# A change to a kernel

A Trainium2 kernel in raw Bass. Each change is traced through the code before it is run; then its result is given, and at the end why.

## The inputs

From the reference program:

~~~python
D_MODEL = 1024
BATCH = 1
SEQ = 512
DEPTH = 2
CTX_LEN = 256
GRID_W = 64
N_EVEN = (DEPTH + 1) // 2
N_ODD = DEPTH // 2
EPS = 1e-6
D_FOURIER = D_MODEL // 2
N_FOURIER_GROUPS = 4
FOURIER_GROUP_DIM = D_FOURIER // N_FOURIER_GROUPS
D_HYENA = D_MODEL // 2
HYENA_EMB_DIM = 33
HYENA_BANDS = (HYENA_EMB_DIM - 1) // 2
HYENA_FILTER_WIDTH = 64
HYENA_TARGET = 1e-2
HYENA_FAST_DECAY_PCT = 0.3
HYENA_SLOW_DECAY_PCT = 1.5
HYENA_MIN_DECAY = math.log(HYENA_TARGET) / HYENA_FAST_DECAY_PCT
HYENA_MAX_DECAY = math.log(HYENA_TARGET) / HYENA_SLOW_DECAY_PCT
MLA_HEADS = 16
Q_LORA_RANK = 256
KV_LORA_RANK = 128
QK_NOPE_DIM = 64
QK_ROPE_DIM = 32
V_HEAD_DIM = 64
QK_HEAD_DIM = QK_NOPE_DIM + QK_ROPE_DIM
ROPE_THETA = 10000.0
Q_BLOCK = 128
D_FF = 2816
N_MEM = 256
DA_HEADS = 4
DA_HEAD_DIM = 64
DA_V_DIM = 2 * DA_HEAD_DIM
DA_WIDTH = DA_HEADS * DA_V_DIM
HG_HEADS = 4
HG_DK = 128
HG_DV = 128
HG_WIDTH = HG_HEADS * HG_DV
HG_CHUNK = 64
HG_MIN_FORGET = 1e-20
MX_HEADS = 4
CONV_W = 3
def setup_inputs(seed=0):
    out = dict(first_inputs(seed))
    for name, value in second_inputs(seed + 1).items():
        if name != "x":
            out[name + "_2"] = value
    return out
def setup_inputs(seed=0):
    import zlib
    import numpy as np
    out = dict(_drawn_inputs(seed))
    spreads = {}
    factors = {'ctx': 3.252,
     'norm1': 7.996,
     'norm2': 33.733,
     'b_mod': 3.244,
     'ffn_conv_b': 64.0,
     'hy_conv_b': 8.0,
     'hy_filt_b1': 8.0,
     'hy_filt_b2': 8.0,
     'hy_filt_b3': 8.0,
     'hy_freq': 8.0,
     'mla_q_a_norm': 63.108,
     'mla_kv_a_norm': 64.0,
     'mla_q_norm': 58.258,
     'mla_k_norm': 64.0,
     'da_lambda_2': 3.129,
     'da_norm_g_2': 33.149,
     'hg_lb_fwd_2': 8.0,
     'hg_lb_bwd_2': 8.0,
     'hg_norm_g_2': 29.293,
     'conv_b_2': 6.651,
     'mem_2': 4.727,
     'w_mem_kv_2': 4.661}
    for name, (base, spread) in spreads.items():
        noise = np.random.default_rng([zlib.crc32(name.encode()), seed]).standard_normal(out[name].shape)
        drawn = base * np.exp(spread * noise) if base else spread * noise
        out[name] = __import__('jax').numpy.asarray(drawn.astype(out[name].dtype))
    for name, factor in factors.items():
        out[name] = (out[name] * factor).astype(out[name].dtype)
    return out
~~~

## The kernel

This version passes the check below. Parts that the changes do not touch are left out, as marked.

~~~python
import math
from contextlib import ExitStack
from functools import partial
import numpy as np
import concourse.bass as bass
from concourse import mybir
ALU = mybir.AluOpType
ACT = mybir.ActivationFunctionType
AX = mybir.AxisListType.X
F32 = mybir.dt.float32
F32R = mybir.dt.float32r
I32 = mybir.dt.int32
U8 = mybir.dt.uint8
D = 1024
S = 512
# ... lines 16 to 19 left out
LN_EPS = 1e-5
# ... lines 21 to 44 left out
    def up(self, *key):
        self.n += 1
        if key:
            assert Steps.counted or key not in self.value, key
            self.value[key] = self.n
        return self.sem, 1
    def at(self, *key):
        if not Steps.counted:
            return self.sem, self.value.get(key, 0)
        return self.sem, self.value[key]
    def now(self):
        return self.sem, self.n
# ... lines 57 to 67 left out
class Banks:
# ... lines 69 to 74 left out
    def take(self, *key):
        b = next(x for x in self.turn if x not in self.kept)
        self.turn.remove(b)
        self.turn.append(b)
        self.former[key], self.holder[b] = self.holder[b], key
        self.place[key] = b
        return b
# ... lines 82 to 89 left out
    def emptied(self, key, steps, *name):
        up = steps.up(*name)
        self.empty[key] = (steps.sem, steps.n)
        return up
    def free(self, *key):
        before = self.former[key]
        if before is None:
            return None, 0
        return self.empty[before] if Steps.counted else (None, 0)
# ... lines 99 to 106 left out
    def wait_ge(self, sem, value):
        if value > self.met.get(id(sem), 0):
            self.met[id(sem)] = value
            self.e.wait_ge(sem, value)
# ... lines 111 to 120 left out
        self.reciprocal, self.memset, self.copy_predicated = e.reciprocal, e.memset, e.copy_predicated
# ... lines 122 to 130 left out
class Ring:
# ... lines 132 to 137 left out
    def raw(self, src, n, parts=128):
# ... lines 139 to 142 left out
    def ask(self, upto):
        while self.asked < min(upto, len(self.splits)):
            src, n = self.splits[self.asked]
# ... lines 146 to 152 left out
        at = self.beside.setdefault(self.n, [])
        if name not in at:
            at.append(name)
    def ap(self, r):
        src, parts, n = self.order[r]
# ... lines 158 to 161 left out
        up = steps.up(*name)
# ... lines 163 to 169 left out
        self.last, self.kt = units[-1][0], units[-1][2]
# ... lines 171 to 175 left out
        for src, n, k0, k1 in srcs:
# ... lines 177 to 180 left out
    def rows(self, src, n0, n1, kt, per=8, k0=0, kind="n"):
# ... lines 182 to 197 left out
def program(nc, dr, out):
    ctx = ExitStack()
    with ctx:
# ... lines 201 to 204 left out
        X = sb("X", [128, 8, S])
# ... lines 206 to 213 left out
        ident = sb("ident", [128, 128])
        ones = sb("ones", [128, 128])
        masks = sb("masks", [128, 5 * 128], U8)
        T = sb("T", [128, NT, 512])
# ... lines 218 to 221 left out
        AR = nc.alloc_sbuf_tensor_at("AR", [128, ARENA], F32, offset=base)
# ... lines 223 to 225 left out
        PS = [ctx.enter_context(nc.psum_tensor(f"ps{i}", [128, 512], F32)) for i in range(8)]
        bank = Banks()
# ... lines 228 to 232 left out
        split, mod, nm, lin, filt, four = (works[x] for x in ("split", "mod", "norm", "lin", "filt", "four"))
# ... lines 234 to 238 left out
        def ps(*key):
            return PS[bank.place[key]]
        def col(name, i, parts=128):
            return pv[0:parts, PCOLS[name] + i:PCOLS[name] + i + 1]
# ... lines 243 to 304 left out
        def rest_to(pool, upto):
            while ring.rest <= min(upto, len(ring.splits) - 1):
# ... lines 307 to 311 left out
                pool.tensor_tensor(WL[:, p % SPLITS, 0:n], ring.ap(r), WH[:, p % SPLITS, 0:n],
                                   ALU.subtract).then_inc(*ring.frees(r, split.g, "low", p))
        def pair_pe(pe, L, ins, pair):
# ... lines 315 to 320 left out
            for k in range(pair[0].kt):
                c = slice(k * 128, k * 128 + 128)
                for g, streams, bs, p in opened:
# ... lines 324 to 326 left out
                    for i, (get, N, ready) in enumerate(streams):
                        o = PS[bs[i]][:, 0:N]
                        xh, xl = get(k)
                        if k == 0:
                            pe.wait_ge(*bank.free(L.name, g.key, i))
                        for done in ready(k):
                            pe.wait_ge(*done)
# ... lines 334 to 338 left out
        def unit_pe(pe, L, g, unit, streams, bs, order=None):
# ... lines 340 to 343 left out
            for k in order:
                c = slice((k - k0) * 128, (k - k0) * 128 + 128)
                high, low = WH[:, p % SPLITS, c], WL[:, p % SPLITS, c]
                first, last = k0 == 0 and k == order[0], k1 == g.kt and k == order[-1]
                for i, (get, N, ready) in enumerate(streams):
                    o = PS[bs[i]][:, 0:N]
                    xh, xl = get(k)
                    if first:
                        pe.wait_ge(*bank.free(L.name, g.key, i))
                    for done in ready(k):
                        pe.wait_ge(*done)
# ... lines 355 to 373 left out
        def token_tiles_pe(pe, L, g, ready):
            bs = [bank.take(L.name, g.key, t) for t in range(4)]
            bank.kept.update(bs)
            for p, k0, k1 in g.units:
                assert ring.next() == p
                pe.wait_ge(*split.g.at("low", p))
                for k in range(k0, k1):
                    c = slice((k - k0) * 512, (k - k0) * 512 + 512)
                    high, low = WH[:, p % SPLITS, c], WL[:, p % SPLITS, c]
                    for done in ready(k):
                        pe.wait_ge(*done)
                    xh, xl = hx(k)
                    for t in range(4):
                        tt = slice(t * 128, t * 128 + 128)
                        if k == 0:
                            pe.wait_ge(*bank.free(L.name, g.key, t))
# ... lines 390 to 402 left out
        def rows_pe(pe, c):
            b = bank.take("mod", c)
            pe.wait_ge(*bank.free("mod", c))
# ... lines 406 to 433 left out
        def adaln_pe(pe, chunks):
            def turned(c):
                b = bank.take("mod_t", c)
                pe.wait_ge(*bank.free("mod_t", c))
# ... lines 438 to 460 left out
        def some_pe(pe, c0, n):
            b = bank.take("mod_n", c0)
            pe.wait_ge(*bank.free("mod_n", c0))
# ... lines 464 to 468 left out
        def some_a(act, c0, n, waits=()):
            for done in waits:
                act.wait_ge(*done)
# ... lines 472 to 482 left out
        def first_sums_a(act, name, src, N, r):
            for k in range(8):
                if k >= 4:
                    act.wait_ge(*nm.v.at("first", name, k - 4 if k > 4 else 1))
                act.activation(T[:, 2 + k % 4 if k else r, 0:N], src(k), ACT.Square).then_inc(*nm.a.up("square", name, k))
        def first_sums_v(dve, name, N, r):
            dve.wait_ge(*nm.a.at("square", name, 0))
            for k in range(1, 8):
                dve.wait_ge(*nm.a.at("square", name, k))
                dve.wait_ge(*nm.v.now())
                dve.tensor_tensor(T[:, r, 0:N], T[:, r, 0:N], T[:, 2 + k % 4, 0:N], ALU.add).then_inc(
                    *nm.v.up("first", name, k))
        def first_sums_pe(pe, name, N, r):
            b = bank.take("sum", name)
# ... lines 497 to 510 stand in the diff
                total_pe(pe, name, 6 + s, N, T[:, 4 + (7 * len(sums) + s) % 2, 0:N], nm.a.at("square", name, 7))
        def gather_g(pool, name, k, acc, src, N, done):
            pool.wait_ge(*done)
            if k == 0:
                pool.tensor_copy(T[:, acc, 0:N], src).then_inc(*nm.g.up("add", name, k))
# ... lines 516 to 521 stand in the diff
                              ALU.add).then_inc(*bank.emptied(("sum", name), nm.v, "ms", name))
        def root_a(act, name, N, r):
            act.wait_ge(*nm.v.at("ms", name))
            act.activation(T[:, r, 0:N], T[:, r, 0:N], ACT.Sqrt).then_inc(*nm.a.up("root", name))
        def inverse_v(dve, name, N, r):
            dve.wait_ge(*nm.a.at("root", name))
            dve.reciprocal(T[:, r, 0:N], T[:, r, 0:N]).then_inc(*nm.v.up("inverse", name))
        class Stream:
            def __init__(self, name, src, N, gain, bias, parts, r=0):
                self.name, self.src, self.N, self.gain, self.bias, self.parts, self.r = name, src, N, gain, bias, parts, r
        def mod_streams(name, i, part, gains):
            res = []
            for s in range(2):
                res.append(Stream(name + "xc"[s], lambda k, s=s: xs[s][:, k, :], (S, SC)[s],
# ... lines 536 to 540 left out
        def in_pool(sts, k, s, inplace):
            return not inplace and (s == 1 if len(sts) == 2 else k % 2 == 1)
        def part_d(sts, j, k, s, inplace):
            return sts[s].src(k) if inplace else T[:, 2 + j % 4, 0:sts[s].N]
        def parts_v(dve, name, sts, inplace=False):
            items = part_items(sts)
            nst = len(sts)
            def low(j):
                k, s = items[j]
                if in_pool(sts, k, s, inplace):
                    return
                hi, lo = sts[s].parts(k)
                dve.wait_ge(*nm.a.at("high", name, j))
# ... lines 554 to 569 stand in the diff
                low(j)
        def parts_a(act, name, sts, inplace=False):
            items = part_items(sts)
            for j, (k, s) in enumerate(items):
                q, d = sts[s], part_d(sts, j, k, s, inplace)
                act.wait_ge(*nm.v.at("scaled", name, j))
                if in_pool(sts, k, s, inplace):
# ... lines 577 to 581 left out
            if inplace:
                for j, (k, s) in enumerate(items):
                    q, d = sts[s], part_d(sts, j, k, s, inplace)
                    act.wait_ge(*nm.v.at("low", name, j))
                    act.activation(d, d, ACT.Identity, bias=q.bias(k)).then_inc(*nm.a.up("kept", name, k))
        def parts_g(pool, name, sts):
            for j, (k, s) in enumerate(part_items(sts)):
                if in_pool(sts, k, s, False):
                    hi, lo = sts[s].parts(k)
                    pool.wait_ge(*nm.a.at("high", name, j))
                    pool.tensor_tensor(lo, part_d(sts, j, k, s, False), hi,
                                       ALU.subtract).then_inc(*nm.g.up("low", name, j))
        def parts_done(name, sts, s, inplace=False):
            return lambda k: [(nm.g if in_pool(sts, k, s, inplace) else nm.v).at("low", name, k * len(sts) + s)]
        def roots_v(dve, sts):
            for q in sts:
                root_v(dve, q.name, q.N, D, q.r, EPS)
            for q in sts:
                inverse_v(dve, q.name, q.N, q.r)
# ... lines 601 to 604 left out
        def norm_a(act, name, sts, c0, n):
            for q in sts:
                root_a(act, q.name, q.N, q.r)
            some_a(act, c0, n, [nm.pe.at("total", q.name) for q in sts])
            parts_a(act, name, sts)
        def ln_sums_a(act, q, n, done):
            act.wait_ge(*done)
            if n >= 2:
                act.wait_ge(*nm.g.at("add", q.name + "2", n - 2))
            act.activation(T[:, 4 + n % 2, :], X[:, n, :], ACT.Square).then_inc(*nm.a.up("square", q.name, n))
        def ln_sums_g(pool, q, n, done):
# ... lines 616 to 641 stand in the diff
            for s in range(nst):
                d = xs[s][:, n, :]
                dve.wait_ge(*split.pe.at("used", g.last))
                dve.scalar_tensor_tensor(d, ps(L.name, g.key, s)[:, 0:(S, SC)[s]],
                                         mods[layer][:, part * 8 + n, s:s + 1], d, ALU.mult, ALU.add).then_inc(
                    *bank.emptied((L.name, g.key, s), lin.v, "res", L.name, g.key, s))
        def residual_a(act, L, g, n, sums):
            for s, name in enumerate(sums):
# ... lines 650 to 653 left out
                act.activation(T[:, 4 + j % 2, 0:(S, SC)[s]], xs[s][:, n, :],
                               ACT.Square).then_inc(*nm.a.up("square", name, n))
        def residual_g(pool, n, sums):
            for s, name in enumerate(sums):
                if n == 7:
                    break
                N = (S, SC)[s]
                gather_g(pool, name, n, 6 + s, T[:, 4 + (n * len(sums) + s) % 2, 0:N], N, nm.a.at("square", name, n))
# ... lines 662 to 674 left out
        def conv_a(act, steps, name, dst, src, w1, b):
            act.activation(dst, src, ACT.Identity, scale=w1, bias=b).then_inc(*steps.up("conv", *name))
# ... lines 677 to 683 left out
        def sine_v(dve, name, dst, src, k, quarter):
            dve.wait_ge(*filt.v.now())
            dve.tensor_scalar(k, src, 1.0 / TWO_PI, 0.25 * quarter, ALU.mult, ALU.add).then_inc(*filt.v.up())
# ... lines 687 to 689 left out
            dve.tensor_scalar(k, k, MAGIC, None, ALU.subtract).then_inc(*filt.v.up())
            dve.wait_ge(*filt.v.now())
            dve.scalar_tensor_tensor(dst, k, -C1, src, ALU.mult, ALU.add).then_inc(*filt.v.up())
# ... lines 693 to 701 left out
        def filter_pe(pe):
            pe.wait_ge(*lds["z"])
            pe.wait_ge(*lds["fw"])
            for li in range(3):
                kp, before = (33, zin) if li == 0 else (64, zt)
                for h, (c0, c1) in enumerate(HALF):
# ... lines 708 to 710 left out
                    pe.wait_ge(*bank.free("filt", li, h))
# ... lines 712 to 716 left out
        def filter_v(dve):
# ... lines 718 to 732 left out
            dve.tensor_tensor(ang, sm[:, 76:80].unsqueeze(2).to_broadcast([128, 4, 8]),
                              sm[:, 68:76].unsqueeze(1).to_broadcast([128, 4, 8]), ALU.mult).then_inc(*filt.v.up())
# ... lines 735 to 800 left out
        def turn_u_pe(pe, s):
# ... lines 802 to 804 left out
            for kt in range(LT):
                b = bank.take("ut", s, kt)
                pe.wait_ge(*bank.free("ut", s, kt))
# ... lines 808 to 819 left out
        def tile_pe(pe, tb, s, kt):
            L, LT = LEN[s]
            for gp in range(2):
                b = bank.take("fa", s, kt, gp)
                pe.wait_ge(*bank.free("fa", s, kt, gp))
# ... lines 825 to 831 left out
            for d in range(2):
                b = bank.take("h", s, kt, d)
                pe.wait_ge(*bank.free("h", s, kt, d))
# ... lines 835 to 840 left out
        def tile_v(dve, s, kt):
# ... lines 842 to 866 left out
            dve.tensor_tensor(hm[s][:, kt, :], T[:, h, :], T[:, h + 1, :], ALU.subtract).then_inc(*hy.v.up("hm", s, kt))
# ... lines 868 to 888 left out
        def four_b_pe(pe, s):
# ... lines 890 to 892 left out
            for kt in range(LT):
# ... lines 894 to 899 left out
                for g in range(4):
                    pe.wait_ge(*bank.free("fb", s, g))
# ... lines 902 to 918 left out
        def four_b_v(dve, s):
            L, LT = LEN[s]
            H = L // 2
            for g in range(4):
# ... lines 923 to 926 left out
                dve.tensor_tensor(y[:, H:L], even, odd_half(s, g), ALU.subtract).then_inc(
                    *bank.emptied(("fb", s, g), four.v, "y", n))
        def sizes_pe(pe):
            b = bank.take("sizes")
            pe.wait_ge(*bank.free("sizes"))
# ... lines 932 to 937 left out
        def sizes_v(dve):
            dve.wait_ge(*hy.pe.at("sizes"))
            dve.reciprocal(sm[:, 192:200], ps("sizes")[:, 0:8]).then_inc(*bank.emptied(("sizes",), hy.v, "rn"))
        def dft_pe(pe, i, which, r):
            s, f = ORDER[i]
            L, LT = LEN[s]
            for j in range(2):
                x = 2 * which + j
                src = ut[s] if which else (hp, hm)[j][s]
# ... lines 947 to 1053 left out
        def idft_a(act, s):
            L = LEN[s][0]
            act.wait_ge(*hy.v.at("rn"))
            for c in range(4):
                act.wait_ge(*hy.pe.at("idft", s, c))
                act.wait_ge(*hy.pe.at("dft", 1 + s, 3, 0))
                act.activation(last_tile(s, c).rearrange("p (t e) -> p e t", e=2),
                               ps("idft", s, c)[:, 0:L].rearrange("p (e t) -> p e t", e=2), ACT.Identity,
                               scale=rn[:, s, c:c + 1]).then_inc(*bank.emptied(("idft", s, c), hy.a, "last", s, c))
# ... lines 1063 to 1363 left out
        def low_rank_a(act):
            for g in L_a.groups:
                cast_to(act, g.last + 2)
                act.wait_ge(*split.pe.at("used", g.last))
                gain = col("mla_q_a_norm", g.key) if g.key < 2 else col("mla_kv_a_norm", 0)
# ... lines 1369 to 1496 left out
        def heads_a(act, n):
# ... lines 1498 to 1509 left out
            for t in range(6):
                act.wait_ge(*mla.pe.at("kv", n, t))
                kv = ps("kv", n, t)[:, :].rearrange("p (h c) -> p h c", h=4)
                act.activation(ktok[:, t, :].rearrange("p (h c) -> p h c", h=4)[:, :, 0:64], kv[:, :, 0:64], ACT.Identity,
                               scale=rkv[:, t:t + 1]).then_inc(*mla.a.up())
                act.activation(VT[n % 2][:, t, :].rearrange("p (h c) -> p h c", h=4), kv[:, :, 64:128], ACT.Identity,
                               scale=rkv[:, t:t + 1]).then_inc(*bank.emptied(("kv", n, t), mla.a, "kv", n, t))
# ... lines 1517 to 1528 left out
            pool.tensor_tensor(squares_of(x), batch(x), batch(x), ALU.mult).then_inc(*mla.g.up("square", n, x))
# ... lines 1530 to 1606 left out
        def lat_scores_pe(pe, i):
# ... lines 1608 to 1610 left out
            for j, (c0, c1) in enumerate(CUTS):
                b = bank.take("ls", i, j)
                pe.wait_ge(*bank.free("ls", i, j))
                pe.matmul(PS[b][:, 0:c1 - c0], QT[n % 2][0:96, h, t * 128:t * 128 + 128], KT[n % 2][0:96, h, c0:c1], True,
                          True).then_inc(*att.pe.up("scores", i, j))
        def lat_max_v(dve, i):
            s8 = sums(i)
            if i >= 4:
                dve.wait_ge(*att.g.at("scaled", i - 4))
# ... lines 1620 to 1626 left out
        def lat_exp_a(act, i):
# ... lines 1628 to 1631 left out
            for j, (c0, c1) in enumerate(CUTS):
                act.activation(Pb[i % 3][:, c0:c1], ps("ls", i, j)[:, 0:c1 - c0], ACT.Exp, bias=s8[:, 2:3],
                               scale=factor(rq, i), accum_out=s8[:, 3 + j:4 + j]).then_inc(
                    *bank.emptied(("ls", i, j), att.a, "exp", i, j))
        def lat_sum_v(dve, i):
# ... lines 1637 to 1640 left out
            dve.reciprocal(s8[:, 5:6], s8[:, 5:6]).then_inc(*att.v.up("sum", i))
        def lat_scale_g(pool, i):
            pool.wait_ge(*att.v.at("sum", i))
            pool.wait_ge(*att.a.at("exp", i, 1))
            pool.tensor_tensor(Pb[i % 3], Pb[i % 3], sums(i)[:, 5:6].to_broadcast([128, 768]), ALU.mult).then_inc(
                *att.g.up("scaled", i))
        def lat_turn_pe(pe, i):
            for x in range(2):
                b = bank.take("lt", i, x)
                pe.wait_ge(*bank.free("lt", i, x))
                pe.wait_ge(*att.g.at("scaled", i))
# ... lines 1652 to 1664 left out
        def lat_values_pe(pe, v, part):
            n, q = v // 4, v // 2
            c0 = v % 2 * 256
            if part == 0 and v % 2 == 0:
                bank.hold("lv", q)
                pe.wait_ge(*bank.free("lv", q))
# ... lines 1671 to 1694 left out
        def lat_low_v(dve, k):
            dve.wait_ge(*trn.a.at("o", k))
            if k < 6:
                dve.tensor_tensor(mixed(k)[1], OT[:, k, :], mixed(k)[0], ALU.subtract).then_inc(*trn.v.up("o", k))
            else:
                dve.tensor_tensor(mixed(k)[1], ps("lv", k)[:, :], mixed(k)[0], ALU.subtract).then_inc(
# ... lines 1701 to 1782 left out
        def scores_pe(pe, A, i):
            for j, kap in enumerate(A.keys(i)):
                b = bank.take("s", A.name, i, j)
                pe.wait_ge(*bank.free("s", A.name, i, j))
                for done in A.ready:
                    pe.wait_ge(*done)
                pe.matmul(PS[b][:, 0:kap.shape[1]], A.q(i), kap, True, True).then_inc(*att.pe.up("scores", A.name, i, j))
        def exp_v(dve, A, i):
# ... lines 1791 to 1796 left out
            if n == 2:
                dve.tensor_scalar(s8[:, 2:3], s8[:, 0:1], s8[:, 1:2], -A.scale, ALU.max, ALU.mult).then_inc(
                    *att.v.up("max", A.name, i))
            else:
                dve.tensor_scalar(s8[:, 2:3], s8[:, 0:1], -A.scale, None, ALU.mult).then_inc(
                    *att.v.up("max", A.name, i))
        def exp_a(act, A, i):
# ... lines 1804 to 1807 left out
            for j, kap in enumerate(A.keys(i)):
                n = kap.shape[1]
                act.activation(A.P[:, i % 2, o:o + n], ps("s", A.name, i, j)[:, 0:n], ACT.Exp, bias=s8[:, 2:3],
                               scale=A.scale, accum_out=s8[:, 3 + j:4 + j]).then_inc(
                    *bank.emptied(("s", A.name, i, j), att.a, "exp", A.name, i, j))
                o += n
        def turn_pe(pe, A, i):
            for x in range(0, A.nk, 4):
                b = bank.take("t", A.name, i, x // 4)
                pe.wait_ge(*bank.free("t", A.name, i, x // 4))
# ... lines 1818 to 1836 left out
        def values_pe(pe, A, i):
            b = bank.take("v", A.name, i)
            pe.wait_ge(*bank.free("v", A.name, i))
# ... lines 1840 to 1846 left out
        def values_v(dve, A, i):
# ... lines 1848 to 1852 left out
            dve.reciprocal(s8[:, 5:6], s8[:, 3:4]).then_inc(*att.v.up())
# ... lines 1854 to 1857 left out
        def plus_v(dve, L, g, n, first, kept):
# ... lines 1859 to 1861 left out
            if first:
                dve.wait_ge(*nm.a.at("kept", kept, n))
                dve.scalar_tensor_tensor(X[:, n, :], X[:, n, :], ALPHA, o, ALU.mult, ALU.add).then_inc(*up)
            else:
                dve.tensor_tensor(X[:, n, :], X[:, n, :], o, ALU.add).then_inc(*up)
        def ln_stream(name, gname, bname, at):
            return Stream(name, lambda k: X[:, k, :], S, lambda k: col(gname, at + k), lambda k: col(bname, at + k), hx)
        def ln_v(dve, q):
# ... lines 1870 to 1876 stand in the diff
        MIX = (MIXD, MIXX, MIXH)
        qt, kt_, vt = buf(0, 4, 512), buf(2048, 4, 512), buf(4096, 4, 512)
        qT2, kT2 = buf(6144, 4, 512), buf(8192, 4, 512)
        scr2 = buf(10240, 512)
# ... lines 1881 to 1886 left out
        def tok_pe(pe, l, ready):
            for g in L_tok[l].groups:
                token_pe(pe, L_tok[l], g, ready)
            for h in range(4):
                for x, (src, dst) in enumerate(((qt, qT2), (kt_, kT2))):
                    b = bank.take("qk", l, h, x)
                    pe.wait_ge(*bank.free("qk", l, h, x))
                    pe.wait_ge(*da.v.at("rotated", l))
                    for t in range(4):
                        m = pe.transpose(PS[b][:, t * 128:t * 128 + 128], src[:, t, h * 128:h * 128 + 128], ident[:, :])
# ... lines 1897 to 1911 left out
        def tok_v(dve, l):
# ... lines 1913 to 1934 left out
            dve.tensor_tensor(sm[:, 78:79], sm[:, 77:78], sm[:, 76:77], ALU.subtract).then_inc(*da.v.up())
# ... lines 1936 to 1941 left out
        def da_pe(pe, l, stage, i):
            h, c = i // 4, (i % 4) * 128
            if stage == 0:
                for d in range(2):
                    b = bank.take("ds", l, i, d)
                    pe.wait_ge(*bank.free("ds", l, i, d))
# ... lines 1948 to 1951 left out
            elif stage == 3:
                b = bank.take("dt", l, i)
                pe.wait_ge(*bank.free("dt", l, i))
# ... lines 1955 to 1958 left out
            elif stage == 4:
                b = bank.take("dv", l, i)
                pe.wait_ge(*bank.free("dv", l, i))
# ... lines 1962 to 1966 left out
        def da_v(dve, l, stage, i):
# ... lines 1968 to 1974 left out
            elif stage == 2:
                dve.wait_ge(*da.a.at("exp", l, i, 1))
                dve.reciprocal(s8[:, 6:8], s8[:, 4:6]).then_inc(*da.v.up())
# ... lines 1978 to 1984 left out
        def da_a(act, l, stage, i):
            s8 = st[:, (i % 4) * 8:(i % 4) * 8 + 8]
            if stage == 1:
# ... lines 1988 to 1992 left out
                for d, Pc in ((0, P0), (1, P1)):
                    act.activation(Pc[:, i % 3, :], ps("ds", l, i, d)[:, :], ACT.Exp, bias=s8[:, 2 + d:3 + d], scale=0.125,
# ... lines 1995 to 2000 left out
                act.copy(PT2[:, i % 2, :], ps("dt", l, i)[:, :]).then_inc(
                    *bank.emptied(("dt", l, i), da.a, "flip", l, i))
            elif stage == 4:
                h = i // 4
# ... lines 2005 to 2012 stand in the diff
                r = ring.raw(dr["w_mk"][l][n], 1024)
                pe.wait_ge(*ring.landed(r))
# ... lines 2015 to 2023 stand in the diff
                    k = 2 * q + j
                    for t in range(2):
                        pe.wait_ge(*bank.free("mv", l, t))
                        m = pe.matmul(PS[bs[t]][:, :], CX[:, k, t * 128:t * 128 + 128],
                                      ring.ap(r)[:, j * 512:j * 512 + 512], k == 0, k == 7)
                m.then_inc(*ring.frees(r, mem.pe, "mv", l, q))
# ... lines 2030 to 2037 left out
        def mem_pe(pe, l, ready):
            if l == 0:
                mem_values_pe(pe, l)
                yield
            for g in L_mq[l].groups:
                linear_pe(pe, L_mq[l], lambda g: [(hx, S, ready)], groups=[g])
# ... lines 2044 to 2110 left out
        def totals(half, slot, h, odd):
            step = 2048 // half
            at = TOTS[half] + slot * step + h * (512 // half) + odd
            first = AR[:, at:at + 1]
            return first, step
        def other_halves(half, h, query):
            first, step = totals(half, 1 if query else 0, h, 1)
            return bass.AP(tensor=first.tensor, offset=first.offset,
                           ap=[first.ap[0], [2, 256 // half], [step - 1, 2], [0, half]])
        def bounds_v(dve, l):
            for d, name in enumerate(("hg_lb_fwd_2", "hg_lb_bwd_2")):
# ... lines 2122 to 2126 left out
                dve.tensor_tensor(e0, a[0], m, ALU.subtract).then_inc(*hg.v.up())
                dve.tensor_tensor(e1, a[1], m, ALU.subtract).then_inc(*hg.v.up("lb", l, d))
# ... lines 2129 to 2131 left out
                dve.reciprocal(m, m).then_inc(*hg.v.up())
# ... lines 2133 to 2142 left out
                dve.tensor_tensor(lb, lb, e0, ALU.subtract).then_inc(*hg.v.up())
# ... lines 2144 to 2165 left out
        def totals_v(dve, l, first, last):
            for n in range(first, last):
# ... lines 2168 to 2174 left out
                else:
                    src = AR[:, former:former + 2 * w].rearrange("p (x s) -> p x s", s=2)
                    dve.wait_ge(*hg.v.now())
                    dve.tensor_tensor(AR[:, at:at + w], src[:, :, 0], src[:, :, 1], ALU.mult).then_inc(*hg.v.up())
# ... lines 2179 to 2200 left out
        HV_TILES = (2, 2, 2, 2, 2, 2, 2, 1, 1)
        def units_at(l, at):
            first, last = sum(HV_TILES[:at]), sum(HV_TILES[:at + 1])
# ... lines 2204 to 2237 left out
        def equal_pe(pe, l, h):
            b = bank.take("eq", l, h)
            pe.wait_ge(*bank.free("eq", l, h))
# ... lines 2241 to 2249 left out
        def level_pe(pe, l, lev, h):
            half = 1 << lev
            b = bank.take("lev", l, lev, h)
            pe.wait_ge(*bank.free("lev", l, lev, h))
# ... lines 2254 to 2343 left out
        def far_pe(pe, l, h):
            for side in range(2):
                b = bank.take("far", l, h, side)
                pe.wait_ge(*bank.free("far", l, h, side))
# ... lines 2348 to 2365 left out
        def recur_out_pe(pe, l, h):
            b = bank.take("ho", l, h)
            pe.wait_ge(*bank.free("ho", l, h))
# ... lines 2369 to 2376 left out
        def recur_out_a(act, l, h):
            act.wait_ge(*hg.pe.at("out", l, h))
            act.activation(T[:, h, :], ps("ho", l, h)[:, :], ACT.Square).then_inc(*hg.a.up("squared", l, h))
# ... lines 2380 to 2399 left out
        def gain_v(dve, l, h):
# ... lines 2401 to 2403 left out
            dve.tensor_tensor(x3, x3, rows[:, g0:g0 + 128].unsqueeze(1).to_broadcast([128, 4, 128]), ALU.mult).then_inc(
# ... lines 2405 to 2407 left out
        def finish_v(dve, l, h):
# ... lines 2409 to 2413 left out
            dve.tensor_scalar(s, s, 1.0 / 128, EPS, ALU.mult, ALU.add).then_inc(*hg.v.up("ms", l, h))
            yield
            dve.wait_ge(*hg.a.at("root", l, h))
            dve.reciprocal(s, s).then_inc(*hg.v.up())
# ... lines 2418 to 2425 left out
        def finish_a(act, l, h):
            yield
            s = sizes_of(h)
            act.wait_ge(*hg.v.at("ms", l, h))
            act.activation(s, s, ACT.Sqrt).then_inc(*hg.a.up("root", l, h))
        def mixed(k):
            return FR[:, k, 0, :], FR[:, k, 1, :]
        def mix_turn_pe(pe, l, k):
            b = bank.take("mix", l, k)
            pe.wait_ge(*bank.free("mix", l, k))
# ... lines 2436 to 2450 left out
        def mix_low_v(dve, l, k):
            dve.wait_ge(*trn.a.at("mix", l, k))
            dve.tensor_tensor(mixed(k)[1], ps("mix", l, k)[:, :], mixed(k)[0],
                              ALU.subtract).then_inc(*bank.emptied(("mix", l, k), trn.v, "mix", l, k))
# ... lines 2455 to 2494 left out
        ln_in = ln_stream("ln_in", "ln_in_g_2", "ln_in_b_2", 0)
        ln_1 = [ln_stream(f"ln1_{l}", "ln1_g_2", "ln1_b_2", 8 * l) for l in range(2)]
        ln_2 = [ln_stream(f"ln2_{l}", "ln2_g_2", "ln2_b_2", 8 * l) for l in range(2)]
        ins_of = [ln_in, ln_2[0]]
        def tensor(pe):
            pe.wait_ge(*lds["ident"])
            pe.wait_ge(*st0.g.at("ones"))
# ... lines 2502 to 2504 left out
            for s, name in enumerate(("n0x", "n0c")):
                first_sums_pe(pe, name, (S, SC)[s], s)
# ... lines 2507 to 2519 left out
            low_rank_pe(pe)
            latent_pe(pe)
            mla_out_pe(pe)
            ring.here("mem0")
# ... lines 2524 to 2530 stand in the diff
                diff(lambda stage, i: da_pe(pe, l, stage, i), mem_pe(pe, l, ready))
                A = mem_attention(l)
                memory(lambda stage, i: (scores_pe, Nothing(), turn_pe, values_pe)[stage](pe, A, i), iter(()))
                recur_in_pe(pe, l, ready)
                hv = hv_pe(pe, l, ready)
                recurrence(lambda at: [next(hv) for _ in range(HV_TILES[at])], lambda h: equal_pe(pe, l, h), lambda lev, h: level_pe(pe, l, lev, h),
                           lambda h: far_pe(pe, l, h), lambda h: recur_out_pe(pe, l, h), lambda h: iter(()),
                           lambda k: mix_turn_pe(pe, l, k))
# ... lines 2539 to 2550 stand in the diff
            dve.tensor_reduce(pick[:, :], ident[:, :].rearrange("p (g s) -> p s g", g=4), AX,
                              ALU.add).then_inc(*mod.v.up("pick"))
            dve.wait_ge(*lds["masks"])
            dve.tensor_copy(masks[:, :], buf(20480, 640).bitcast(I32)).then_inc(*st0.v.up("masks"))
# ... lines 2555 to 2578 left out
            ln_v(dve, ln_in)
            for l in range(2):
# ... lines 2581 to 2588 left out
                           lambda h: finish_v(dve, l, h), lambda k: mix_low_v(dve, l, k))
                mix_v(dve, l, ins_of[l].name)
                ln_v(dve, ln_1[l])
                ffb_v(dve, l, ln_1[l].name)
# ... lines 2593 to 2603 stand in the diff
            act.activation(cs[:, :, 0], pv[:, PCOLS["c"]:PCOLS["c"] + 8], ACT.Silu).then_inc(*mod.a.up())
            act.activation(cs[:, :, 1], pv[:, PCOLS["c_ctx"]:PCOLS["c_ctx"] + 8], ACT.Silu).then_inc(*mod.a.up("cond"))
            act.wait_ge(*lds["x"])
            first_sums_a(act, "n0x", lambda k: X[:, k, :], S, 0)
            act.wait_ge(*lds["cx"])
            act.wait_ge(*nm.v.at("first", "n0x", 7))
# ... lines 2610 to 2614 left out
            for q in sts:
                root_a(act, q.name, q.N, q.r)
# ... lines 2617 to 2633 left out
            last_ffn_a(act, L_ffn1, ln_in, lambda j, n: col("ffn_conv_w", 66 + 22 * j + n),
                       lambda n: col("ffn_conv_b", 22 + n), False)
            ln_a(act, ln_in)
            mem_keys_a(act, 0)
            for l in range(2):
# ... lines 2639 to 2647 left out
                mix_a(act, l, ln_1[l])
                ln_a(act, ln_1[l])
                if l == 0:
                    mem_keys_a(act, 1)
                ffb_a(act, l)
# ... lines 2653 to 2659 stand in the diff
                    *nm.a.up("last", k))
        def gpsimd(pool):
            pool.memset(cs[:, :, :], 0.0).then_inc(*st0.g.up("zero"))
            pool.memset(ones[:, :], 1.0).then_inc(*st0.g.up("ones"))
# ... lines 2664 to 2676 left out
            last_ffn_g(pool, L_ffn1, ln_in)
            for l in range(2):
# ... lines 2679 to 2685 left out
                mix_g(pool, l, ln_1[l])
                last_ffn_g(pool, L_ffb[l], ln_2[l])
        def sync(sp):
            sp.dma_start(pv[:, :], dr["pv"]).then_inc(*lds["pv"])
            sp.dma_start(ident[:, :], dr["ident"]).then_inc(*lds["ident"])
            sp.dma_start(X[:, :, :], dr["xT"]).then_inc(*lds["x"])
            sp.dma_start(CX[:, :, :], dr["ctxT"]).then_inc(*lds["cx"])
            sp.dma_start(buf(20480, 640).bitcast(I32), dr["masks"]).then_inc(*lds["masks"])
            for r in range(len(ring.order) + 1):
# ... lines 2695 to 2708 left out
                if r < len(ring.order):
                    src, parts, n = ring.order[r]
                    if r >= SLOTS:
                        sp.wait_ge(*ring.freed[r - SLOTS])
                    sp.dma_start(ring.ap(r), src).then_inc(ring.landed(r)[0], 16)
            for k in range(0, 8, 2):
                sp.wait_ge(*nm.a.at("last", k + 1))
                sp.dma_start(out[:, k:k + 2, :], X[:, k:k + 2, :]).then_inc(s_out, 16)
# ... lines 2717 to 2804 left out
        K, N = w.shape[-2:]
# ... lines 2806 to 2809 left out
        K, N = w.shape[-2:]
# ... lines 2811 to 2866 left out
~~~

## The check

Each version is built for the chip and then run in the instruction-level simulator with its race detector on. The run must end, and the outputs must be finite and agree with the reference within bounds. A version can fail by a data race, a semaphore race, a deadlock, NaN or inf, wrong values, a read of memory that it has not written, or a refusal by the build. The simulator fills memory that was never written with NaN and refuses most reads of bytes that still belong to an earlier tile.

## Change 1, to the kernel above

~~~diff
--- before.py
+++ after.py
@@ -497,14 +497,13 @@
             pe.wait_ge(*bank.free("sum", name))
             pe.wait_ge(*nm.v.at("first", name, 7))
             pe.matmul(PS[b][:, 0:N], ones[:, :], T[:, r, 0:N], True, True).then_inc(*nm.pe.up("total", name))
-        def total_pe(pe, name, acc, N, last, done, bname="sum"):
-            b = bank.take(bname, name)
-            pe.wait_ge(*bank.free(bname, name))
+        def total_pe(pe, name, acc, N, last, done):
+            b = bank.take("sum", name)
+            pe.wait_ge(*bank.free("sum", name))
             pe.wait_ge(*nm.g.at("add", name, 6))
             pe.matmul(PS[b][:, 0:N], ones[:, :], T[:, acc, 0:N], True, False)
             pe.wait_ge(*done)
-            pe.matmul(PS[b][:, 0:N], ones[:, :], last, False, True).then_inc(
-                *nm.pe.up("total" if bname == "sum" else "mean", name))
+            pe.matmul(PS[b][:, 0:N], ones[:, :], last, False, True).then_inc(*nm.pe.up("total", name))
         def totals_pe(pe, sums):
             for s, name in enumerate(sums):
                 N = (S, SC)[s]
@@ -516,6 +515,20 @@
             else:
                 pool.wait_ge(*nm.g.at("add", name, k - 1))
                 pool.tensor_tensor(T[:, acc, 0:N], T[:, acc, 0:N], src, ALU.add).then_inc(*nm.g.up("add", name, k))
+        def quarters_pe(pe, b, at, src, N, first, last):
+            w = N // 4
+            for g in range(4):
+                m = pe.matmul(PS[b][32 * g:32 * g + 32, at:at + w], ones[:, 0:32], src[:, g * w:g * w + w], first, last)
+            return m
+        def whole_pe(pe, name, N, at):
+            w = N // 4
+            b = bank.take("whole", name)
+            pe.wait_ge(*bank.free("whole", name))
+            pe.wait_ge(*nm.v.at("inverse", name))
+            for g in range(4):
+                m = pe.matmul(PS[b][:, g * w:g * w + w], ident[:, 32 * g:32 * g + 1].to_broadcast([128, 128]),
+                              T[:, 0, at:at + w], True, True)
+            m.then_inc(*nm.pe.up("whole", name))
         def root_v(dve, name, N, DD, r, eps):
             dve.wait_ge(*nm.pe.at("total", name))
             dve.tensor_scalar(T[:, r, 0:N], ps("sum", name)[:, 0:N], 1.0 / DD, eps, ALU.mult,
@@ -554,16 +567,19 @@
                 dve.scalar_tensor_tensor(lo, part_d(sts, j, k, s, inplace), sts[s].bias(k), hi, ALU.add,
                                          ALU.subtract).then_inc(*nm.v.up("low", name, j))
             for q in sts:
-                dve.wait_ge(*nm.v.at("inverse", q.name))
+                dve.wait_ge(*(nm.pe.at("whole", q.name) if inplace else nm.v.at("inverse", q.name)))
             dve.wait_ge(*nm.v.now())
             for j, (k, s) in enumerate(items):
                 if inplace:
-                    dve.wait_ge(*nm.g.at("off", sts[0].name, k))
+                    dve.wait_ge(*(nm.v if k < OFF else nm.g).at("off", sts[0].name, k))
                 if j >= 4 and not inplace:
                     dve.wait_ge(*(nm.g if in_pool(sts, *items[j - 4], inplace) else nm.v).at("low", name, j - 4))
                 q = sts[s]
-                dve.scalar_tensor_tensor(part_d(sts, j, k, s, inplace), q.src(k), q.gain(k), T[:, q.r, 0:q.N], ALU.mult,
-                                         ALU.mult).then_inc(*nm.v.up("scaled", name, j))
+                root = ps("whole", q.name)[:, :] if inplace else T[:, q.r, 0:q.N]
+                up = nm.v.up("scaled", name, j) if k < 7 or not inplace else bank.emptied(("whole", q.name), nm.v, "scaled",
+                                                                                          name, j)
+                dve.scalar_tensor_tensor(part_d(sts, j, k, s, inplace), q.src(k), q.gain(k), root, ALU.mult,
+                                         ALU.mult).then_inc(*up)
                 if j >= nst:
                     low(j - nst)
             for j in range(len(items) - nst, len(items)):
@@ -616,26 +632,47 @@
             if n < 7:
                 gather_g(pool, q.name, n, 6, X[:, n, :], S, done)
                 gather_g(pool, q.name + "2", n, 7, T[:, 4 + n % 2, :], S, nm.a.at("square", q.name, n))
+        OFF = 2
         def ln_pe(pe, q, done):
-            total_pe(pe, q.name, 6, S, X[:, 7, :], done, "mean")
-            total_pe(pe, q.name + "2", 7, S, T[:, 5, :], nm.a.at("square", q.name, 7))
+            name = q.name
+            mean, first, second = (bank.take(x, name) for x in ("mean", "first", "sum"))
+            for x in ("mean", "first", "sum"):
+                pe.wait_ge(*bank.free(x, name))
+            pe.wait_ge(*nm.g.at("add", name, 6))
+            pe.matmul(PS[mean][:, :], ones[:, :], T[:, 6, :], True, False)
+            quarters_pe(pe, first, 0, T[:, 6, :], S, True, False)
+            pe.wait_ge(*nm.g.at("add", name + "2", 6))
+            quarters_pe(pe, second, 0, T[:, 7, :], S, True, False)
+            pe.wait_ge(*done)
+            quarters_pe(pe, first, 0, X[:, 7, :], S, False, True).then_inc(*nm.pe.up("first total", name))
+            pe.matmul(PS[mean][:, :], ones[:, :], X[:, 7, :], False, True).then_inc(*nm.pe.up("mean", name))
+            pe.wait_ge(*nm.a.at("square", name, 7))
+            quarters_pe(pe, second, 0, T[:, 5, :], S, False, True).then_inc(*nm.pe.up("total", name))
+        def off_v(dve, q, k):
+            dve.wait_ge(*nm.a.at("mean", q.name))
+            up = nm.v.up("off", q.name, k) if k < OFF - 1 else bank.emptied(("mean", q.name), nm.v, "off", q.name, k)
+            dve.scalar_tensor_tensor(X[:, k, :], ps("mean", q.name)[:, :], -1.0 / D, X[:, k, :], ALU.mult,
+                                     ALU.add).then_inc(*up)
         def spread_v(dve, q):
-            mean = ps("mean", q.name)[:, :]
-            dve.wait_ge(*nm.a.at("mean", q.name))
-            dve.scalar_tensor_tensor(T[:, 2, :], mean, 1.0 / D, T[:, 1, :], ALU.mult, ALU.mult).then_inc(
-                *bank.emptied(("mean", q.name), nm.v))
+            t = T[:, 0, 0:128]
+            dve.wait_ge(*nm.a.at("square of mean", q.name))
+            dve.wait_ge(*nm.pe.at("total", q.name))
+            dve.scalar_tensor_tensor(t, ps("sum", q.name)[:, 0:128], 1.0 / D, T[:, 2, 0:128], ALU.mult,
+                                     ALU.subtract).then_inc(*bank.emptied(("sum", q.name), nm.v))
             dve.wait_ge(*nm.v.now())
-            dve.wait_ge(*nm.pe.at("total", q.name + "2"))
-            dve.scalar_tensor_tensor(T[:, 0, :], ps("sum", q.name + "2")[:, :], 1.0 / D, T[:, 2, :], ALU.mult,
-                                     ALU.subtract).then_inc(*bank.emptied(("sum", q.name + "2"), nm.v))
-            dve.wait_ge(*nm.v.now())
-            dve.tensor_scalar(T[:, 0, :], T[:, 0, :], 0.0, LN_EPS, ALU.max, ALU.add).then_inc(*nm.v.up("ms", q.name))
-            inverse_v(dve, q.name, S, 0)
+            dve.tensor_scalar(t, t, 0.0, LN_EPS, ALU.max, ALU.add).then_inc(*nm.v.up("ms", q.name))
+            off_v(dve, q, 0)
+            dve.wait_ge(*nm.a.at("root", q.name))
+            dve.reciprocal(t, t).then_inc(*nm.v.up("inverse", q.name))
+            off_v(dve, q, 1)
         def mean_a(act, q):
+            act.wait_ge(*nm.pe.at("first total", q.name))
+            act.activation(T[:, 2, 0:128], ps("first", q.name)[:, 0:128], ACT.Square, scale=1.0 / D).then_inc(
+                *bank.emptied(("first", q.name), nm.a, "square of mean", q.name))
             act.wait_ge(*nm.pe.at("mean", q.name))
             act.mul(T[:, 1, :], ps("mean", q.name)[:, :], 1.0 / D).then_inc(*nm.a.up("mean", q.name))
         def ln_g(pool, q):
-            for k in range(8):
+            for k in range(OFF, 8):
                 pool.wait_ge(*nm.a.at("mean", q.name))
                 pool.tensor_tensor(X[:, k, :], X[:, k, :], T[:, 1, :], ALU.subtract).then_inc(*nm.g.up("off", q.name, k))
         def residual_v(dve, L, g, n, part, layer, nst):
@@ -1870,7 +1907,7 @@
             spread_v(dve, q)
             parts_v(dve, q.name, [q], True)
         def ln_a(act, q):
-            root_a(act, q.name, S, 0)
+            root_a(act, q.name, 128, 0)
             parts_a(act, q.name, [q], True)
         flat = CX[:, :, :].rearrange("p a b -> p (a b)").rearrange("p (a b) -> p a b", a=4)
         MIXD, MIXX, MIXH = buf(20480, 4, 512), buf(22528, 4, 512), flat
@@ -2005,8 +2042,10 @@
                 act.wait_ge(*da.pe.at("values", l, i))
                 act.copy(MIXD[:, i % 4, h * 128:h * 128 + 128], ps("dv", l, i)[:, 0:128]).then_inc(
                     *bank.emptied(("dv", l, i), da.a, "out", l, i))
-        def mem_keys_pe(pe, l):
+        def mem_keys_pe(pe, l, between):
             for n in range(4):
+                if n == 1:
+                    between()
                 b = bank.take("mk", l, n)
                 pe.wait_ge(*bank.free("mk", l, n))
                 pe.wait_ge(*lds[f"mem{l}"])
@@ -2015,9 +2054,11 @@
                 for k in range(8):
                     m = pe.matmul(PS[b][:, 0:SC], ring.ap(r)[:, k * 128:k * 128 + 128], CX[:, k, :], k == 0, k == 7)
                 m.then_inc(*ring.frees(r, mem.pe, "mk", l, n))
-        def mem_values_pe(pe, l):
+        def mem_values_pe(pe, l, between=lambda: None):
             bs = [bank.take("mv", l, t) for t in range(2)]
             for q in range(4):
+                if q == 1:
+                    between()
                 r = ring.raw(dr["w_mv"][l][0][q], 1024)
                 pe.wait_ge(*ring.landed(r))
                 for j in range(2):
@@ -2524,7 +2565,7 @@
             sts = mod_streams("n3", 1, 3, "norm2")[0:1]
             ffn_pe(pe, L_ffn1, lambda s: parts_done("n3", sts, s))
             ln_pe(pe, ln_in, lin.v.at("res", L_ffn1.name, L_ffn1.groups[-1].key, 0))
-            mem_keys_pe(pe, 0)
+            mem_keys_pe(pe, 0, lambda: whole_pe(pe, ln_in.name, S, 0))
             for l in range(2):
                 ready = parts_done(ins_of[l].name, [ins_of[l]], 0, True)
                 tok_pe(pe, l, ready)
@@ -2539,12 +2580,15 @@
                 mix_pe(pe, l)
                 ln_pe(pe, ln_1[l], lin.v.at("res", L_mix[l].name, 7, 0))
                 if l == 0:
-                    mem_keys_pe(pe, 1)
+                    mem_keys_pe(pe, 1, lambda: whole_pe(pe, ln_1[0].name, S, 0))
+                else:
+                    whole_pe(pe, ln_1[1].name, S, 0)
                 ready1 = parts_done(ln_1[l].name, [ln_1[l]], 0, True)
                 ffn_pe(pe, L_ffb[l], lambda s: ready1)
                 ln_pe(pe, ln_2[l], lin.v.at("res", L_ffb[l].name, L_ffb[l].groups[-1].key, 0))
                 if l == 0:
-                    mem_values_pe(pe, 1)
+                    mem_values_pe(pe, 1, lambda: whole_pe(pe, ln_2[0].name, S, 0))
+            whole_pe(pe, ln_2[1].name, S, 0)
         def vector(dve):
             dve.wait_ge(*lds["pv"])
             dve.wait_ge(*lds["ident"])
@@ -2593,11 +2637,12 @@
                 if l == 0:
                     ln_v(dve, ln_2[l])
             spread_v(dve, ln_2[1])
-            dve.wait_ge(*nm.v.now())
+            dve.wait_ge(*nm.pe.at("whole", ln_2[1].name))
             for k in range(8):
-                dve.wait_ge(*nm.g.at("off", ln_2[1].name, k))
-                dve.scalar_tensor_tensor(X[:, k, :], X[:, k, :], col("ln2_g_2", 8 + k), T[:, 0, :], ALU.mult,
-                                         ALU.mult).then_inc(*nm.v.up("last", k))
+                dve.wait_ge(*(nm.v if k < OFF else nm.g).at("off", ln_2[1].name, k))
+                up = nm.v.up("last", k) if k < 7 else bank.emptied(("whole", ln_2[1].name), nm.v, "last", k)
+                dve.scalar_tensor_tensor(X[:, k, :], X[:, k, :], col("ln2_g_2", 8 + k), ps("whole", ln_2[1].name)[:, :],
+                                         ALU.mult, ALU.mult).then_inc(*up)
         def scalar(act):
             act.wait_ge(*lds["pv"])
             act.wait_ge(*st0.g.at("zero"))
@@ -2653,7 +2698,7 @@
                 if l == 0:
                     ln_a(act, ln_2[l])
                     mem_values_a(act, 1)
-            root_a(act, ln_2[1].name, S, 0)
+            root_a(act, ln_2[1].name, 128, 0)
             for k in range(8):
                 act.wait_ge(*nm.v.at("last", k))
                 act.activation(X[:, k, :], X[:, k, :], ACT.Identity, bias=col("ln2_b_2", 8 + k)).then_inc(
~~~

### Trace

1. Hunks in order.
- total_pe loses `bname`; always bank "sum", key "total".
- New quarters_pe: four matmuls into partitions 32g..32g+32, columns at..at+w, w = 128. New whole_pe: bank "whole", waits nm.v "inverse", reads `ident` and `T[:, 0, 0:128]`, raises nm.pe "whole".
- parts_v in place: waits "whole", takes "off" from nm.v for k < 2, reads the root from PSUM, empties "whole" at k = 7.
- ln_pe: banks "mean", "first", "sum"; keys "first total", "mean", "total". New off_v (X[:, 0..1]). spread_v on 128 columns. mean_a squares "first" into `T[:, 2, 0:128]`. ln_g starts at k = 2.
- ln_a and the last root_a use N = 128.
- mem_keys_pe and mem_values_pe call `between()` at n or q = 1.
- tensor places whole_pe four ways; vector's tail reads "whole".

2. Values of the quarters. With `ones[:, 0:32]` as lhsT (K = 128, M = 32), quadrant g holds the column sums of tokens 128g..128g+127 on all its 32 partitions. "first" gets T6 plus X7, the sum of x. "sum" gets T7 plus T5, the sum of squares. `Square, scale=1/D` gives the squared mean, and spread_v forms E[x²] − mean², clamps it and adds eps. All of these share one layout, so the variance is unchanged.

3. Written-bits. Do the four first matmuls clear each other? The Trainium skill, "PSUM — Partial Sum Buffer", states that the zero region is the bank times the quadrants written, and that groups in different quadrants are independent. g = 0..3 write partitions 0, 32, 64, 96, one quadrant each. The later `False, True` matmuls hit set bits and add. "mean", "first" and "sum" are three separate takes from the rotation, so three banks; interleaving is harmless. All are column tiles with K = 128, so no two row tiles share a bank.

4. Legality. Output start partitions 0/32/64/96 are the permitted tile positions. In whole_pe lhsT is column 32g of `ident` with step 0 over 128 columns: lhsT[k, m] = 1 for k = 32g. Output columns 128g.. then receive row 32g of t on all partitions, the inverse root of tokens 128g..; g = 3 gives row 96, columns 384..511. Dim 0 still steps one row and the operand is fp32 SBUF. On a zero column step for the stationary operand the Trainium skill does not say; this stays an open risk of refusal. Each whole matmul is `True, True` on disjoint columns, so cleared bits leave data intact. Each new DVE instruction has a single PSUM tensor input.

5. Bank "mean" has two readers, `act.mul` and off_v. off_v waits `nm.a.at("mean")` first, so ACT has finished and the total is complete. off_v(1) empties the bank behind off_v(0) on the same queue. "first" is read only by ACT and emptied there; "sum" is read only by spread_v after "total".

6. In-place writes of X[:, 0] and X[:, 1] by off_v. Earlier readers are gather_g and the squares. PE waited "add" 6 for both names before the "mean" matmul, and the add chains wait each on the previous one and on each square. So off_v follows them through "mean". ln_g at k = 7 writes X7, which PE reads in "first total" and "mean"; both precede ACT's "mean". ACT's square of X7 comes earlier on ACT than `act.mul`, and nm.a counts in order, so it is covered as well. The call site of mean_a is left out.

7. `T[:, 2, 0:128]` is now written by ACT instead of DVE. Among the earlier users are parts_a and parts_v of the non-inplace norm "n3", or the old spread. The write waits "first total", which follows the residual `done`, which follows the FFN matmuls that waited every "low". For later norms the previous spread_v read of T2 precedes "inverse", "whole", the parts and the next residual. Its reader waits "square of mean". Other uses of T2 (T[:, h] in tile_v, recur_out_a) lie upstream of the same residual; those lines are partly left out.

8. `T[:, 0, 0:128]`. DVE writes it, `wait_ge(now)`, writes again and raises "ms"; ACT takes the root; DVE waits "root" and raises "inverse"; PE waits "inverse". off_v(0) between them touches only X. The next writer of T0 must follow PE's read: DVE waits "whole" before the parts, and later ACT and Pool work sits behind "scaled". Only 128 columns are read, all written.

9. Same-engine order on DVE. In parts_v, k = 0 and 1 wait nm.v "off", after `wait_ge(now)`. In the tail `wait_ge(now)` is dropped, but k = 0, 1 wait "off" on nm.v, and T0 is no longer read there. k = 2..7 wait nm.g "off". At k = 7 `bank.emptied` still registers "scaled" 7 or "last" 7, which ACT waits on.

10. Bank rotation and deadlock. With eight banks, `take` moves the chosen one to the end. Sequence: mean, first, sum, mk0, whole, mk1, mk2, mk3, then the ninth take (tok_pe) reuses mean, emptied by off_v(1). Before the change it was mean, sum, mk0..3. whole_pe waits "inverse", which needs ACT's mean_a and root_a; in `scalar`, `ln_a` precedes `mem_keys_a`, so ACT needs nothing of mk first. ACT empties mk0 only after parts_a, which needs "whole"; could whole's `free` wait on mk0? Whole takes a different bank, whose former holder is an FFN or mix bank emptied before the norm. mk1..3 likewise take older banks. "whole" is reused 8 takes on and freed by "scaled" 7, which depends on no later PE work.

11. mem_values_pe: mean, first, sum, mv0, mv1, whole: six banks, so whole cannot land on an open mv accumulation, unless three or more banks are kept; `kept` handling is left out. The mv `free` waits are for older holders. ACT runs `ln_a(ln_2[0])` before `mem_values_a`, so there is no cycle. The l = 0 call uses the default no-op. ring.raw order is unchanged.

12. Keys. "sum" and "total" now use q.name rather than name + "2"; spread_v reads the same keys, and root_v is not called for these streams. Each ln stream gets exactly one whole_pe: ln_in, ln1_0, ln1_1, ln2_0, ln2_1. The three banks of ln_pe wait `free` up front on FFN banks emptied by residual_v, which needs only earlier PE work.

13. Weighing. No certain fault appears in the printed lines. The riskiest new access is off_v's read of bank "mean" beside ACT's, together with its in-place write of X, closed by `dve.wait_ge(*nm.a.at("mean", q.name))`. The open points are the zero-step stationary operand and the left-out users of T0 and T2. The forecast is a pass.

Verdict before the run: it passes the check (chance of passing: 77 in 100).

### Result

The version passed the check. It also gave the right result on a Trainium2 chip.

## Why change 1 passed

A near version failed with a data race:

~~~text
PsumBankConflict: PSUM bank conflict (core 0): PE WRITE(ps2) and the earlier PE WRITE(ps2) both use PSUM bank 2, partitions 0-31, and nothing orders them: the earlier instruction is PE instruction #7701 and engine PE is only synchronized with PE instructions through #7692. PSUM collision: two Tensor Engine matmuls from different row tiles (stationary operands at SBUF partitions 0 and 32, tiling mode 32x128) write the same PSUM bank quadrant (partitions 0-127 and 0-127) without ordering. The PE array runs different row tiles of one tiling mode concurrently; on trn2 this is NRT error 1004 (PSUM_COLLISION) at 4 or more fp32 columns per matmul and silently wrong sums at 1-2 columns.
[cut]
~~~

From that version to this one:

~~~diff
--- before.py
+++ after.py
@@ -527,6 +527,6 @@
             pe.wait_ge(*nm.v.at("inverse", name))
             for g in range(4):
-                m = pe.matmul(PS[b][:, g * w:g * w + w], ones[32 * g:32 * g + 1, :], T[32 * g:32 * g + 1, 0, at:at + w],
-                              True, True)
+                m = pe.matmul(PS[b][:, g * w:g * w + w], ident[:, 32 * g:32 * g + 1].to_broadcast([128, 128]),
+                              T[:, 0, at:at + w], True, True)
             m.then_inc(*nm.pe.up("whole", name))
         def root_v(dve, name, N, DD, r, eps):
~~~

The place most open to a fault is `whole_pe`: four matmuls write columns 0, 128, 256 and 384 onward of one bank, each on partitions 0-127, with no wait between them. The rule comes from the Trainium skill, "PSUM — Partial Sum Buffer", and the message repeats its first half: different row tiles of one tiling mode run concurrently and must not write one bank and quadrant unordered, while column tiles on disjoint partitions may.

The near version picked the row by slicing: `ones[32 * g:32 * g + 1, :]` with `T[32 * g:32 * g + 1, 0, at:at + w]`. Each g started at another partition, so each was its own row tile. The message names stationary operands at partitions 0 and 32, tiling 32x128, bank 2, which are g = 0 and g = 1. At 128 columns each, the rule gives error 1004 on trn2; that version on a chip is not run.

The passing line picks the row by value. `ident[:, 32 * g:32 * g + 1].to_broadcast([128, 128])` and `T[:, 0, at:at + w]` start at partition 0 with K = 128, so all four share one row tile, and the one-hot column selects row 32g. `quarters_pe` also keeps K = 128 and gives each g its own quadrant.

The trace in hindsight. The forecast was right. Steps 3 and 4 decided it, but the row-tile check covered only the matmuls of `ln_pe`, and step 13 ranked `off_v` riskiest rather than `whole_pe`.

False steps:
- Step 1, "four ways": `tensor` has five calls of `whole_pe`.
- Step 8, "touches only X": `off_v` also reads `ps("mean", q.name)`.
- Step 11, "three or more banks are kept": whole reaches mv0 only when two banks rotate, so six kept.
- Step 12, "FFN banks emptied by residual_v": `ln_pe` for `ln_1[l]` follows `mix_pe`, not an FFN, and the lines that empty those banks are partly left out.

The build and the chip run settle the zero-step stationary operand; the race detector flagged no left-out user of T0 or T2. Steps 6, 7, 10, 11 and 12 rested on left-out lines: the call of `mean_a`, the emptying of mk0, former bank holders and `kept`.

To carry over. When a change puts several matmuls into one PSUM bank with no wait between them, write down each one's operand start partition and K as well as its output partitions. Short operands of one tiling mode starting at 0, 32, 64 and 96 are separate row tiles and, unordered, collide on a shared bank quadrant, even on disjoint columns.
